# A change to a kernel

A Trainium2 kernel in Tile for eight cores. Each change is traced through the code before it is run; then its result is given, and at the end why.

## The inputs

From the reference program:

~~~python
D_MODEL = 1024
BATCH = 1
SEQ = 512
DEPTH = 1
PLE_DIM = 256
D_CONV = 512
CONV_A_WIDTH = 3
N_HEADS = 4
HEAD_K = 128
HEAD_V = 128
D_DN_K = N_HEADS * HEAD_K
D_DN_V = N_HEADS * HEAD_V
CONV_DN_WIDTH = 3
CHUNK = 64
D_FF = 4 * D_MODEL
EPS = 1e-6
SPLITS = (D_CONV, D_CONV, D_CONV, 2 * D_DN_K + D_DN_V, D_DN_V,
          N_HEADS, N_HEADS, N_HEADS, N_HEADS, D_MODEL, D_MODEL)
D_IN_PROJ = sum(SPLITS)
kernel_name = "hybrid_gated_conv_deltanet_encoder_block"
_drawn_inputs = setup_float32
def setup_float32(seed: int = 0) -> dict:
    key = jax.random.key(0)
    ks = jax.random.split(key, 24)
    L = DEPTH
    f32 = jnp.float32
    def dense(k, fan_in, fan_out):
        return jax.random.normal(k, (L, fan_in, fan_out), f32) * fan_in ** -0.5
    def gain(k, n):
        return 1.0 + 0.02 * jax.random.normal(k, (L, n), f32)
    a_log_f = jnp.log(jax.random.uniform(ks[5], (L, N_HEADS), f32, 1.0, 16.0))
    a_log_b = jnp.log(jax.random.uniform(ks[6], (L, N_HEADS), f32, 1.0, 16.0))
    def dt_bias(k):
        u = jax.random.uniform(k, (L, N_HEADS), f32)
        dt = jnp.exp(u * (jnp.log(0.1) - jnp.log(0.001)) + jnp.log(0.001))
        return dt + jnp.log(-jnp.expm1(-dt))
    return {
        "x": jax.random.normal(ks[0], (BATCH, SEQ, D_MODEL), f32),
        "p": jax.random.normal(ks[1], (DEPTH, BATCH, SEQ, PLE_DIM), f32),
        "g_mix": gain(ks[2], D_MODEL),
        "w_in": dense(ks[3], D_MODEL, D_IN_PROJ),
        "conv_a": jax.random.normal(ks[4], (L, CONV_A_WIDTH, D_CONV), f32) * CONV_A_WIDTH ** -0.5,
        "conv_qkv": jax.random.normal(ks[7], (L, CONV_DN_WIDTH, 2 * D_DN_K + D_DN_V), f32) * CONV_DN_WIDTH ** -0.5,
        "a_log_f": a_log_f,
        "a_log_b": a_log_b,
        "dt_bias_f": dt_bias(ks[8]),
        "dt_bias_b": dt_bias(ks[9]),
        "g_dn_norm": gain(ks[10], HEAD_V),
        "w_a_out": dense(ks[11], D_CONV, D_MODEL),
        "w_dn_out": dense(ks[12], D_DN_V, D_MODEL),
        "w_o": dense(ks[13], D_MODEL, D_MODEL),
        "g_ffn": gain(ks[14], D_MODEL),
        "w_ff1": dense(ks[15], D_MODEL, D_FF),
        "w_ff2": dense(ks[16], D_FF, D_MODEL),
        "g_ple": gain(ks[17], D_MODEL),
        "w_ple_gate": dense(ks[18], D_MODEL, D_MODEL),
        "w_ple_proj": dense(ks[19], PLE_DIM, D_MODEL),
        "g_final": 1.0 + 0.02 * jax.random.normal(ks[20], (D_MODEL,), f32),
    }
def setup_float32(seed=0):
    import zlib
    import numpy as np
    out = dict(_drawn_inputs(seed))
    spreads = {}
    factors = {'g_mix': 2.929,
     'a_log_f': 24.317,
     'g_dn_norm': 35.199,
     'g_ffn': 13.674,
     'g_ple': 200.0,
     'g_final': 25.949,
     'dt_bias_f': 51.32,
     'w_ple_gate': 24.48,
     'p': 8.0,
     'w_ple_proj': 8.0}
    for name, (base, spread) in spreads.items():
        noise = np.random.default_rng([zlib.crc32(name.encode()), seed]).standard_normal(out[name].shape)
        drawn = base * np.exp(spread * noise) if base else spread * noise
        out[name] = __import__('jax').numpy.asarray(drawn.astype(out[name].dtype))
    for name, factor in factors.items():
        out[name] = (out[name] * factor).astype(out[name].dtype)
    return out
def setup_inputs():
    return {k: jnp.asarray(v).astype(jnp.bfloat16) for k, v in setup_float32(0).items()}
~~~

## The kernel

This version passes the check below. Parts that the changes do not touch are left out, as marked.

~~~python
import numpy as np
import ml_dtypes
import concourse.bass as bass
import concourse.tile as tile
from concourse import mybir
BF = mybir.dt.bfloat16
F32 = mybir.dt.float32
F16 = mybir.dt.float16
SYNC = mybir.DependencyInfo(mybir.DependencyClass.Sync, mybir.DependencyReason.DATA)
NOSYNC = mybir.DependencyInfo(mybir.DependencyClass.NoSync, mybir.DependencyReason.DATA)
ACT = mybir.ActivationFunctionType
ALU = mybir.AluOpType
GROUPS = [list(range(8))]
EPS = 1e-6
def input_shard_spec():
    eight = ("core_a", "core_b", "hbm")
    return {
        "w_ff1": (None, None, eight),
        "w_ff2": (None, eight, None),
    }
def _tables():
    i = np.arange(128)
    j_, i_ = np.meshgrid(i, i, indexing="ij")
    ident = (j_ == i_).astype(np.float32)
# ... lines 25 to 28 left out
        same = (j_ // (2 * b)) == (i_ // (2 * b))
        masks.append((same & ((j_ // b) % 2 == 0) & ((i_ // b) % 2 == 1)).astype(np.float32))
    fold = ((j_ % 64) == (i_ % 64)).astype(np.float32)
    low = (j_ > i_).astype(np.float32)
# ... lines 33 to 35 left out
def kernel(tc, ins, outs):
# ... lines 37 to 40 left out
    t_bf = nc.inline_tensor(tab_bf, name="tab_bf")
    w_in = ins["w_in"][0].rearrange("(k p) c -> p k c", p=128)
    from contextlib import ExitStack
    with ExitStack() as es:
        sb = es.enter_context(tc.sbuf_pool(name="sb", bufs=1))
        pp = es.enter_context(tc.psum_pool(name="pp", bufs=1))
        def T(name, shape, dt=BF):
            return sb.tile(shape, dt, name=name)
        def TT(name, shape, dt, tag, bufs):
            return sb.tile(shape, dt, name=name, tag=tag, bufs=bufs)
        def PS(shape, dt=F32, tag="ps"):
            return pp.tile(shape, dt, name=tag, tag=tag, bufs={"ps": 3, "pq": 3, "pf": 2}[tag])
        H_PIECES = 4
        F_PIECES = ((0, 1), (2, 3), (4, 5), (6,), (7,))
        rec_e = T("rec_e", [128, 8, 6, 32])
# ... lines 56 to 60 left out
        cc = es.enter_context(tc.collective(replica_groups=GROUPS, shared_outs=shared, sems=len(shared)))
# ... lines 62 to 64 left out
        def table(name, after=()):
            p = nc.scalar.preload_act_table_set(name)
            for a in after:
                tc.add_manual_dep(p.ins, a.ins.name, NOSYNC, reason="table order")
            def use(a):
                tc.add_manual_dep(a.ins, p.ins.name, NOSYNC, reason="table order")
                return a
            return use
        with tc.manual_schedule(engines={mybir.EngineType.SP}):
# ... lines 74 to 84 left out
            ps_w = PS([128, 512], tag="pq")
            def keep_warm(n, width):
                for _ in range(n):
                    nc.tensor.matmul(ps_w[:, 0:width], lhsT=warm[:, 0:128], rhs=warm[:, 0:width], start=True, stop=True)
            keep_warm(10, 512)
            tab_ln = table("natural_log_exp_and_others")
            x_all = TT("x_all", [128, 4, 1024], BF, "s_x", 1)
            x_sb = [x_all[:, n, :] for n in range(4)]
            for n in range(4):
# ... lines 94 to 109 left out
            for i, (nm, off) in enumerate((("k", 2048), ("q", 1536), ("v", 2560))):
                wq[nm] = w_qkv[:, i]
                nc.sync.dma_start(out=wq[nm], in_=w_in[:, :, bass.ds(off + hd * 128, 128)])
                if i == 0:
                    nc.scalar.dma_start(out=w_ab[:], in_=w_in[:, :, 3584:3600])
                    nc.scalar.dma_start(out=cb[:], in_=t_bf[:])
            for i, (nm, off) in enumerate((("b", 0), ("x", 1024), ("c", 512), ("z", 3072))):
                wq[nm] = w_bxcz[:, i]
                nc.sync.dma_start(out=wq[nm], in_=w_in[:, :, bass.ds(off + hd * 128, 128)])
# ... lines 119 to 123 left out
            w_a = T("w_a", [128, 4, 1024])
            nc.sync.dma_start(out=w_a[:], in_=ins["w_a_out"][0].rearrange("(k p) c -> p k c", p=128))
            w_d = T("w_d", [128, 4, 1024])
            nc.sync.dma_start(out=w_d[:], in_=ins["w_dn_out"][0].rearrange("(k p) c -> p k c", p=128))
            x_own = T("x_own", [64, 1024])
            p_own = T("p_own", [64, 256])
# ... lines 130 to 139 left out
        ident = cp[:, 0, :]
        perm = T("perm", [128, 128])
        nc.vector.tensor_copy(perm[:], cp[:, bass.ds(dr, 1), :].rearrange("p o c -> p (o c)"))
        incl, low = cb[:, 0, :], cb[:, 1, :]
# ... lines 144 to 152 left out
        xT = TT("xT", [128, 8, 512], BF, "s_xT", 1)
        ssq = T("ssq", [128, 4], F32)
        lnx = T("lnx", [128, 4], F32)
        rx = T("rx", [128, 4], F32)
        rx_row = T("rx_row", [128, 512], F32)
        rx_loc = T("rx_loc", [128, 4], F32)
        gm = T("gm", [128, 8], F32)
        ps = PS([128, 8], BF)
        nc.tensor.transpose(ps[:], rows0[:], ident[0:8, 0:8])
        nc.vector.tensor_copy(gm[:], ps[:])
        ps = PS([128, 36], BF)
# ... lines 164 to 171 left out
        diag = T("diag", [128, 4, 3, 128], F16)
        for j in range(3):
            nc.vector.tensor_scalar(out=diag[:, 1, j, :], in0=ident, scalar1=taps[:, j, 1:2], scalar2=None, op0=ALU.mult)
        def stat(n):
            junk = TT(f"junk{n}", [128, 1024], BF, "f2k", 6)
            if n % 2 == 0:
                nc.scalar.activation(junk[:], x_sb[n], ACT.Square, accum_out=ssq[:, n:n + 1])
            else:
                nc.vector.scalar_tensor_tensor(out=junk[:], in0=x_sb[n], scalar=1.0, in1=x_sb[n],
                                               op0=ALU.mult, op1=ALU.mult, accum_out=ssq[:, n:n + 1])
        def transposes(hf):
            for k in range(8):
                ps = PS([128, 256], BF, tag=("ps", "pf")[k % 2])
                for n in range(2):
                    nc.tensor.transpose(ps[:, 128 * n:128 * n + 128], x_sb[2 * hf + n][:, 128 * k:128 * k + 128], perm[:])
                keep_warm(1, 256)
                dst = xT[:, k, 256 * hf:256 * hf + 256]
                if k % 2 == 0:
                    nc.scalar.activation(dst, ps[:], ACT.Copy, scale=gm[:, k:k + 1])
                else:
                    nc.vector.tensor_scalar(out=dst, in0=ps[:], scalar1=gm[:, k:k + 1], scalar2=None, op0=ALU.mult)
        def split(name, src, n):
            hi = T(name + "_hi", [128, n])
            nc.vector.tensor_copy(hi[:], src)
            lo = T(name + "_lo", [128, n])
            nc.vector.tensor_tensor(lo[:], src, hi[:], ALU.subtract)
            return hi, lo
        def rows_of(ps, parts, n0, n1, rhs):
            for n in range(n0, n1):
                for i, p in enumerate(parts):
                    nc.tensor.matmul(ps[:, 128 * (n - n0):128 * (n - n0) + 128], lhsT=p[:, n - n0:n - n0 + 1].to_broadcast([128, 128]),
                                     rhs=rhs, start=(i == 0), stop=(i == 1))
        ln_exp = []
        ps_l = PS([128, 4], tag="pq")
        def rstd(hf):
            hs = slice(2 * hf, 2 * hf + 2)
            tab_ln(nc.scalar.activation(lnx[:, hs], ssq[:, hs], ACT.Ln, scale=1.0 / 1024, bias=eps_t[:]))
            ln_exp.append(tab_ln(nc.scalar.activation(rx[:, hs], lnx[:, hs], ACT.Exp, scale=-0.5)))
            parts = split(f"rx{hf}", rx[:, hs], 2)
            ps = PS([128, 256], tag="pq")
            rows_of(ps, parts, 2 * hf, 2 * hf + 2, perm[:])
            nc.scalar.activation(rx_row[:, 256 * hf:256 * hf + 256], ps[:], ACT.Copy)
            for i, p in enumerate(parts):
                nc.tensor.matmul(ps_l[:, hs], lhsT=perm[:], rhs=p[:], start=(i == 0), stop=(i == 1))
        stat(0)
        transposes(0)
        stat(1)
        rstd(0)
        transposes(1)
        stat(2)
        stat(3)
        rstd(1)
        nc.vector.tensor_copy(rx_loc[:], ps_l[:])
        ps = PS([128, 16], tag="pq")
# ... lines 226 to 232 left out
        dtb = sc2[:, 1:2]
        tab_sp = table("softplus", ln_exp)
        def proj(w, lo, hi, tag):
            ps = PS([128, hi - lo], tag=tag)
            for k in range(8):
                nc.tensor.matmul(ps[:], lhsT=w[:, k, :], rhs=xT[:, k, lo:hi], start=(k == 0), stop=(k == 7))
            return ps
        act = {}
        exp_tanh = []
        def qkv(nm, t, tag, halves):
            ps = proj(wq[nm], 0, 512, tag)
            pre = T(f"pre_{nm}", [128, 514], F16)
            nc.gpsimd.memset(pre[:, 0:1], 0.0)
            nc.gpsimd.memset(pre[:, 513:514], 0.0)
            o = T(f"act_{nm}", [128, 512], F16)
            act[nm] = o
            cuts = ((0, 257), (257, 512)) if halves else ((0, 512),)
            for lo, hi in cuts:
                nc.vector.tensor_tensor(pre[:, 1 + lo:1 + hi], ps[:, lo:hi], rx_row[:, lo:hi], ALU.mult)
            cuts = ((0, 256), (256, 512)) if halves else ((0, 512),)
            for lo, hi in cuts:
                pc2 = PS([128, hi - lo], tag=tag)
                for j in range(3):
                    nc.tensor.matmul(pc2[:], lhsT=diag[:, t, j, :], rhs=pre[:, lo + j:hi + j], start=(j == 0), stop=(j == 2))
                th = TT(f"th_{nm}", [128, hi - lo], F32, "th_k" if halves else "f2k", 2 if halves else 6)
                exp_tanh.append(tab_exp(nc.scalar.activation(th[:], pc2[:], ACT.Tanh)))
                nc.vector.scalar_tensor_tensor(out=o[:, lo:hi], in0=th[:], scalar=1.0, in1=pc2[:], op0=ALU.add, op1=ALU.mult)
        ps_ab = PS([128, 4, 16], tag="pq")
# ... lines 261 to 264 left out
        ab = T("ab", [128, 4, 2], F32)
        nc.vector.tensor_tensor(ab[:], ps_ab[:, :, bass.ds(4 * dr + hd, 2, 8)],
                                rx_loc[:].unsqueeze(2).to_broadcast([128, 4, 2]), ALU.mult)
        sp_in = T("sp_in", [128, 8], F32)
        nc.vector.tensor_scalar(out=sp_in[:, 0:4], in0=ab[:, :, 1], scalar1=dtb, scalar2=None, op0=ALU.add)
        nc.vector.tensor_scalar(out=sp_in[:, 4:8], in0=ab[:, :, 0], scalar1=-1.0, scalar2=None, op0=ALU.mult)
        sp = T("sp", [128, 8], F32)
        tab_exp = table("exp_and_others", [tab_sp(nc.scalar.activation(sp[:], sp_in[:], ACT.Softplus))])
        gneg = T("gneg", [128, 4], F32)
# ... lines 274 to 278 left out
        g_parts = split("gneg", gneg[:], 4)
        gneg_f = (T("gneg_hf", [128, 4], F32), T("gneg_lf", [128, 4], F32))
        nc.vector.tensor_copy(gneg_f[0][:], g_parts[0][:])
        nc.vector.tensor_tensor(gneg_f[1][:], gneg[:], gneg_f[0][:], ALU.subtract)
        g_low = [TT(f"g_low{i}", [128, 4, 128], BF, "g_low", 2) for i in range(2)]
        ps_s = PS([128, 4, 128], tag="pq")
        for n in range(4):
            for i in range(2):
                nc.vector.tensor_scalar(out=g_low[i][:, n, :], in0=low, scalar1=gneg_f[i][:, n:n + 1], scalar2=None, op0=ALU.mult)
# ... lines 288 to 296 left out
        NT = T("NT", [128, 4, 128], F16)
        nm_all = TT("nm_all", [128, 7, 4, 128], F16, "big", 1)
        nm = [nm_all[:, l] for l in range(7)]
        P, X = [None, None], [None, None]
# ... lines 301 to 331 left out
        def lower(l):
            for g in range(2):
                ps = PS([128, 2, 128])
                for n in range(2):
                    nc.tensor.matmul(ps[:, n, :], lhsT=nm[l][:, 2 * g + n, :], rhs=X[g][:, n, :], start=True, stop=True)
                Y[g] = TT(f"Y{l}{g}", [128, 2, 128], F16, f"Y{g}", 2)
                nc.scalar.activation(Y[g][:], ps[:], ACT.Copy)
        Y = [None, None]
        lower(1)
        for l in range(1, 7):
            Yl = list(Y)
            if l < 6:
                for g in range(2):
                    ps = PS([128, 2, 128])
                    for n in range(2):
                        if g == 0:
                            nc.tensor.matmul(ps[:, n, :], lhsT=ident, rhs=X[g][:, n, :], start=True, stop=False)
                        nc.tensor.matmul(ps[:, n, :], lhsT=P[g][:, n, :], rhs=Yl[g][:, n, :], start=(g == 1), stop=True)
# ... lines 350 to 355 left out
                lower(l + 1)
            for g in range(2):
                ps = PS([128, 2, 128])
                for n in range(2):
                    nc.tensor.matmul(ps[:, n, :], lhsT=Yl[g][:, n, :], rhs=P[g][:, n, :], start=True, stop=True)
# ... lines 361 to 366 left out
        ps = PS([128, 12], tag="pq")
# ... lines 368 to 381 left out
        ps = PS([128, 4, 128], tag="pq")
# ... lines 383 to 385 left out
        ps = PS([128, 4, 128], tag="pq")
# ... lines 387 to 390 left out
        qkv("q", 0, "pq", False)
# ... lines 392 to 394 left out
        ps = PS([128, 512], tag="pq")
# ... lines 396 to 402 left out
        ps = PS([128, 512], tag="pq")
# ... lines 404 to 410 left out
        ps = PS([128, 4], tag="pq")
# ... lines 412 to 417 left out
        ps = PS([128, 512], tag="pq")
# ... lines 419 to 421 left out
        UW = T("UW", [128, 4, 256])
# ... lines 423 to 429 left out
        MT = T("MT", [128, 2, 128])
# ... lines 431 to 435 left out
        S = []
        for n in range(3):
# ... lines 438 to 442 left out
            nc.scalar.activation(s_[:], ps[:], ACT.Copy)
            S.append(s_)
        ps = PS([128, 3, 128], tag="pq")
# ... lines 446 to 460 left out
        inc = cc.remote_dma_broadcast_einops(rec_o[:], snd_o[:], remote_sem=cc.sems[1], rearrange="R p S c -> S p R c")
        cc.wait_inc(cc.sems[1], inc, acquire=[rec_o[:]])
        snd_e = T("snd_e", [128, 8, 6, 32])
        def slot(m):
            return snd_e[:, :, m, :]
        def v32(ap):
            return ap.rearrange("p (j c) -> p j c", c=32)
        def TE(name, n, dt=F32):
            return TT(name, [128, n], dt, "te", 6)
        ps = PS([128, 64], BF, tag="pf")
        nc.tensor.transpose(ps[:], rows[:], ident[0:64, 0:64])
        pc = T("pc", [128, 64], F32)
        nc.vector.tensor_copy(pc[:], ps[:])
        g_ffn, g_ple, g_dn = pc[:, 32:40], pc[:, 40:48], pc[:, 48:49]
        tapa = T("tapa", [128, 24], F32)
        nc.vector.tensor_copy(tapa[:, 0:12], pc[:, 0:12])
        nc.vector.tensor_copy(tapa[:, 12:24].rearrange("p (j h) -> p j h", h=4), pc[:, 0:12].rearrange("p (j h) -> p j h", h=4)[:, ::-1, :])
        taps_a = T("taps_a", [128, 3], F32)
        nc.vector.tensor_copy(taps_a[:], tapa[:, bass.ds(dr * 12 + hd, 3, 4)])
        for j in range(3):
            nc.gpsimd.tensor_scalar(diag[:, 3, j, :], ident, taps_a[:, j:j + 1], None, op0=ALU.mult)
        ps_b = proj(wq["b"], 0, 257, "pf")
        bsb = TE("bsb", 257)
        nc.vector.tensor_tensor(bsb[:], ps_b[:], rx_row[:, 0:257], ALU.mult)
        ps_x = proj(wq["x"], 0, 257, "pf")
        xsb = TE("xsb", 257)
        nc.vector.tensor_tensor(xsb[:], ps_x[:], rx_row[:, 0:257], ALU.mult)
        bx = T("bx", [128, 258])
        nc.gpsimd.memset(bx[:, 0:1], 0.0)
        nc.gpsimd.tensor_tensor(bx[:, 1:258], bsb[:], xsb[:], ALU.mult)
        ps_c = proj(wq["c"], 0, 256, "pf")
        csb = TE("csb", 256)
        nc.vector.tensor_tensor(csb[:], ps_c[:], rx_row[:, 0:256], ALU.mult)
        ps = PS([128, 256], tag="pf")
        for j in range(3):
            nc.tensor.matmul(ps[:], lhsT=diag[:, 3, j, :], rhs=bx[:, j:j + 256], start=(j == 0), stop=(j == 2))
        nc.vector.tensor_tensor(slot(0), v32(ps[:]), v32(csb[:]), ALU.mult)
        ps_z = proj(wq["z"], 0, 256, "pf")
        zh = TE("zh", 256)
        nc.vector.scalar_tensor_tensor(out=zh[:], in0=ps_z[:], scalar=0.5, in1=rx_row[:, 0:256], op0=ALU.mult, op1=ALU.mult)
        zt = TE("zt", 256)
        exp_tanh.append(tab_exp(nc.scalar.activation(zt[:], zh[:], ACT.Tanh)))
        nc.vector.scalar_tensor_tensor(out=slot(1), in0=v32(zt[:]), scalar=1.0, in1=v32(zh[:]), op0=ALU.add, op1=ALU.mult)
        for i, (nm_, c) in enumerate((("ga", 0), ("ga", 1), ("gd", 0), ("gd", 1))):
            ps = proj(wg[nm_][:, :, 128 * c:128 * c + 128], 0, 256, "pf")
            gh = TE(f"gh{i}", 256)
            nc.vector.tensor_tensor(gh[:], ps[:], rx_row[:, 0:256], ALU.mult)
            gt = TE(f"gt{i}", 256)
            exp_tanh.append(tab_exp(nc.scalar.activation(gt[:], gh[:], ACT.Tanh, scale=0.5)))
            nc.gpsimd.tensor_scalar(slot(2 + i), v32(gt[:]), 0.5, 0.5, op0=ALU.mult, op1=ALU.add)
        inc = cc.remote_dma_broadcast_einops(rec_e[:], snd_e[:], remote_sem=cc.sems[0], rearrange="R p S m c -> S p R m c")
        cc.wait_inc(cc.sems[0], inc, acquire=[rec_e[:]])
        def unpack(name, m, eng):
            t = T(name, [128, 4, 64])
            eng(t[:, :, 0:32], rec_e[:, 0:8:2, m, :])
            eng(t[:, :, 32:64], rec_e[:, 1:8:2, m, ::-1])
            return t
        def act_copy(o, i):
            nc.scalar.activation(o, i, ACT.Copy)
        zg = T("zg", [128, 4, 64])
        nc.vector.tensor_scalar(out=zg[:, :, 0:32], in0=rec_e[:, 0:8:2, 1, :], scalar1=g_dn, scalar2=None, op0=ALU.mult)
        got_e = nc.vector.tensor_scalar(out=zg[:, :, 32:64], in0=rec_e[:, 1:8:2, 1, ::-1], scalar1=g_dn, scalar2=None, op0=ALU.mult)
# ... lines 523 to 525 left out
        def load_after(tile_, src, dep):
            d = nc.sync.dma_start(out=tile_[:], in_=src.rearrange("(k p) c -> p k c", p=128))
            tc.add_manual_dep(d.ins, dep.ins.name, SYNC, reason="keep the queues free for the exchange")
# ... lines 529 to 534 left out
        ps = PS([128, 256])
        nc.tensor.matmul(ps[:], lhsT=ones_b[:], rhs=osq[:], start=True, stop=True)
        lno = TT("lno", [128, 256], F32, "te", 6)
        tab_ln2(nc.scalar.activation(lno[:], ps[:], ACT.Ln, scale=1.0 / 128, bias=eps_t[:]))
        ro = TT("ro", [128, 256], F32, "te", 6)
        tab_th = table("exp_and_others", [tab_ln2(nc.scalar.activation(ro[:], lno[:], ACT.Exp, scale=-0.5))])
        oz = TT("oz", [128, 4, 64], F32, "te", 6)
# ... lines 542 to 569 left out
        h1 = T("h1", [128, 8, 64], F32)
        hsq = T("hsq", [128, 8, 2, 64])
        for g in range(H_PIECES):
# ... lines 573 to 583 left out
            inc = cc.remote_dma_broadcast_einops(rec_h[g][:], s[:], remote_sem=sem_h[g], repeat="R p k c -> S p R k c")
            cc.wait_inc(sem_h[g], inc, acquire=[rec_h[g][:]])
        ps_f = [PS([128, 512], tag=("ps", "ps", "ps", "pq")[m]) for m in range(4)]
        for g in range(H_PIECES):
# ... lines 588 to 592 left out
        w_2 = TT("w_2", [128, 4, 1024], BF, "s_x", 1)
        load_after(w_2, ins["w_ff2"][0], last_h)
        w_gt = []
        for i, tag in enumerate(("s_xT", "s_g")):
            t = TT(f"w_g{i}", [128, 4, 1024], BF, tag, 1)
            load_after(t, ins["w_ple_gate"][0, 512 * i:512 * i + 512], last_h)
            w_gt.append(t)
        fa = TT("fa", [128, 4, 512], BF, "big", 1)
        for m in range(4):
            for c in range(2):
                cs = slice(256 * c, 256 * c + 256)
                r = TT(f"fr{m}", [128, 256], F32, "te", 6)
                nc.scalar.activation(r[:], ps_f[m][:, cs], ACT.Relu)
                nc.vector.tensor_tensor(fa[:, m, cs], r[:], r[:], ALU.mult)
        ps = PS([128, 65], tag="pf")
# ... lines 608 to 620 left out
        ps = PS([128, 2, 64], BF, tag="pf")
# ... lines 622 to 624 left out
        ps = PS([128, 512], tag="pf")
# ... lines 626 to 630 left out
        tail = es.enter_context(tc.manual_schedule(engines={mybir.EngineType.PE}))
# ... lines 632 to 637 left out
        for d, m in order:
# ... lines 639 to 641 left out
            if m == 3:
# ... lines 643 to 648 left out
                if j == len(F_PIECES[i]) - 1:
                    inc = cc.remote_dma_broadcast_einops(rec_f[i][:], snd_f[i][:], remote_sem=sem_f[i], rearrange="R p S k c -> S p R k c")
                    cc.wait_inc(sem_f[i], inc, acquire=[rec_f[i][:]])
        h2f = T("h2f", [128, 8, 64], F32)
        h2g = T("h2g", [128, 8, 64])
# ... lines 654 to 657 left out
        ps_m = PS([128, 1], tag="pf")
        def reduce(i):
            pcs = F_PIECES[i]
            n = len(pcs)
            ks = slice(pcs[0], pcs[-1] + 1)
            ps = PS([128, n, 64])
            nc.tensor.matmul(ps[:], lhsT=ident, rhs=h1r[:, ks], start=True, stop=False)
            for r in range(8):
                nc.tensor.matmul(ps[:], lhsT=ident, rhs=rec_f[i][:, r], start=False, stop=(r == 7))
            nc.scalar.activation(h2f[:, ks], ps[:], ACT.Copy)
            nc.vector.tensor_tensor(h2g[:, ks], h2f[:, ks], g_ple[:, ks].unsqueeze(2).to_broadcast([128, n, 64]), ALU.mult)
            nc.scalar.activation(h2s2[:, ks], h2f[:, ks].unsqueeze(2).to_broadcast([128, n, 2, 64]), ACT.Square)
            nc.vector.tensor_copy(h2b[:, ks], h2f[:, ks])
        def gate(i):
            for k in F_PIECES[i]:
                for c in range(2):
                    nc.tensor.matmul(ps_g[64 * c:64 * c + 64, :], lhsT=h2g[:, k, :], rhs=w_gt[k // 4][:, k % 4, 512 * c:512 * c + 512],
                                     start=(k == 0), stop=(k == 7))
        def square_sum(i):
            for k in F_PIECES[i]:
                nc.tensor.matmul(ps_m[:], lhsT=h2s2[:, k].rearrange("p a c -> p (a c)"), rhs=ones_b[:, 0:1], start=(k == 0), stop=(k == 7))
        def residual(i):
            for k in F_PIECES[i]:
                c = k // 4
                nc.tensor.matmul(ps_h[64 * c:64 * c + 64, 128 * (k % 4):128 * (k % 4) + 128], lhsT=h2b[:, k, :], rhs=ident, start=True, stop=True)
# ... lines 683 to 698 left out
        gate(4)
        square_sum(4)
# ... lines 701 to 717 left out
        ps = PS([128, 2])
# ... lines 719 to 726 left out
        for c in range(2):
            cs = slice(256 * c, 256 * c + 256)
            nc.vector.scalar_tensor_tensor(out=yo[:, c, :], in0=h3[:, cs], scalar=rs3[:], in1=gf[:, cs], op0=ALU.mult, op1=ALU.mult)
            inc = cc.remote_dma_broadcast_einops(rec_y[c][:], yo[:, c, :], remote_sem=sem_y[c], repeat="R p c -> S p R c")
            cc.wait_inc(sem_y[c], inc, acquire=[rec_y[c][:]])
        for c in range(2):
            for h in range(2):
# ... lines 734 to 743 left out
~~~

## The check

Each version is built for the chip and then run in the instruction-level simulator with its race detector on. The run must end, and the outputs must be finite and agree with the reference within bounds. A version can fail by a data race, a semaphore race, a deadlock, NaN or inf, wrong values, a read of memory that it has not written, or a refusal by the build. The simulator fills memory that was never written with NaN and refuses most reads of bytes that still belong to an earlier tile. Tile gives a tile its slot at its first write; tiles of one tag take their slots in the order in which the code first writes them, while other ready work may be reordered; a deadlock over slots is found when the kernel is built. The race detector takes semaphore waits and drains, with what follows from them, as order. Queue order serves between TensorE's matmuls and transposes, except in the row-tile case below; on another engine it does not order a compute instruction's write after an earlier compute instruction's read, whatever the distance. It also counts as data races, when nothing orders them, two engines on one PSUM bank and 32-partition quadrant, reads included; two matmuls from different row tiles of one tiling mode into one bank and quadrant; and two Pool instructions in which different Q7 cores both read or both write the same 16 partitions, the cores being counted from each operand's start partition. A wait on an engine's compute instruction covers its earlier compute instructions. Most reads of SBUF or PSUM bytes last written under another tensor's name are refused, padding included.

## Change 1, to the kernel above

~~~diff
--- before.py
+++ after.py
@@ -49,7 +49,7 @@
         def TT(name, shape, dt, tag, bufs):
             return sb.tile(shape, dt, name=name, tag=tag, bufs=bufs)
         def PS(shape, dt=F32, tag="ps"):
-            return pp.tile(shape, dt, name=tag, tag=tag, bufs={"ps": 3, "pq": 3, "pf": 2}[tag])
+            return pp.tile(shape, dt, name=tag, tag=tag, bufs={"ps": 4, "pq": 2, "pf": 2}[tag])
         H_PIECES = 4
         F_PIECES = ((0, 1), (2, 3), (4, 5), (6,), (7,))
         rec_e = T("rec_e", [128, 8, 6, 32])
@@ -89,6 +89,7 @@
             keep_warm(10, 512)
             tab_ln = table("natural_log_exp_and_others")
             x_all = TT("x_all", [128, 4, 1024], BF, "s_x", 1)
+            xn = TT("xn", [128, 4, 1024], F16, "s_xn", 1)
             x_sb = [x_all[:, n, :] for n in range(4)]
             for n in range(4):
                 blk = n + dr * (3 - 2 * n)
@@ -111,8 +112,8 @@
                 wq[nm] = w_qkv[:, i]
                 nc.sync.dma_start(out=wq[nm], in_=w_in[:, :, bass.ds(off + hd * 128, 128)])
                 if i == 0:
-                    nc.scalar.dma_start(out=w_ab[:], in_=w_in[:, :, 3584:3600])
-                    nc.scalar.dma_start(out=cb[:], in_=t_bf[:])
+                    nc.sync.dma_start(out=w_ab[:], in_=w_in[:, :, 3584:3600])
+                    nc.sync.dma_start(out=cb[:], in_=t_bf[:])
             for i, (nm, off) in enumerate((("b", 0), ("x", 1024), ("c", 512), ("z", 3072))):
                 wq[nm] = w_bxcz[:, i]
                 nc.sync.dma_start(out=wq[nm], in_=w_in[:, :, bass.ds(off + hd * 128, 128)])
@@ -123,7 +124,7 @@
                 nc.sync.dma_start(out=wg[nm], in_=w_in[:, :, bass.ds(off + hd * 256, 256)])
             w_a = T("w_a", [128, 4, 1024])
             nc.sync.dma_start(out=w_a[:], in_=ins["w_a_out"][0].rearrange("(k p) c -> p k c", p=128))
-            w_d = T("w_d", [128, 4, 1024])
+            w_d = TT("w_d", [128, 4, 1024], BF, "s_xn", 1)
             nc.sync.dma_start(out=w_d[:], in_=ins["w_dn_out"][0].rearrange("(k p) c -> p k c", p=128))
             x_own = T("x_own", [64, 1024])
             p_own = T("p_own", [64, 256])
@@ -138,7 +139,7 @@
             w_o = T("w_o", [128, 8, 1024])
             nc.sync.dma_start(out=w_o[:], in_=ins["w_o"][0].rearrange("(k p) c -> p k c", p=128))
         ident = cp[:, 0, :]
-        perm = T("perm", [128, 128])
+        perm = T("perm", [128, 128], F16)
         nc.vector.tensor_copy(perm[:], cp[:, bass.ds(dr, 1), :].rearrange("p o c -> p (o c)"))
         incl, low = cb[:, 0, :], cb[:, 1, :]
         fold_f = T("fold_f", [128, 128], F32)
@@ -150,12 +151,10 @@
         nc.vector.memset(half[:, 4:8], -0.5)
         eps_t = T("eps_t", [128, 1], F32)
         nc.vector.memset(eps_t[:], EPS)
-        xT = TT("xT", [128, 8, 512], BF, "s_xT", 1)
+        xT = TT("xT", [128, 8, 512], F16, "s_xT", 1)
         ssq = T("ssq", [128, 4], F32)
         lnx = T("lnx", [128, 4], F32)
         rx = T("rx", [128, 4], F32)
-        rx_row = T("rx_row", [128, 512], F32)
-        rx_loc = T("rx_loc", [128, 4], F32)
         gm = T("gm", [128, 8], F32)
         ps = PS([128, 8], BF)
         nc.tensor.transpose(ps[:], rows0[:], ident[0:8, 0:8])
@@ -181,9 +180,9 @@
                                                op0=ALU.mult, op1=ALU.mult, accum_out=ssq[:, n:n + 1])
         def transposes(hf):
             for k in range(8):
-                ps = PS([128, 256], BF, tag=("ps", "pf")[k % 2])
+                ps = PS([128, 256], F16, tag=("ps", "pf")[k % 2])
                 for n in range(2):
-                    nc.tensor.transpose(ps[:, 128 * n:128 * n + 128], x_sb[2 * hf + n][:, 128 * k:128 * k + 128], perm[:])
+                    nc.tensor.transpose(ps[:, 128 * n:128 * n + 128], xn[:, 2 * hf + n, 128 * k:128 * k + 128], perm[:])
                 keep_warm(1, 256)
                 dst = xT[:, k, 256 * hf:256 * hf + 256]
                 if k % 2 == 0:
@@ -202,26 +201,20 @@
                     nc.tensor.matmul(ps[:, 128 * (n - n0):128 * (n - n0) + 128], lhsT=p[:, n - n0:n - n0 + 1].to_broadcast([128, 128]),
                                      rhs=rhs, start=(i == 0), stop=(i == 1))
         ln_exp = []
-        ps_l = PS([128, 4], tag="pq")
-        def rstd(hf):
+        def normalize(hf):
             hs = slice(2 * hf, 2 * hf + 2)
             tab_ln(nc.scalar.activation(lnx[:, hs], ssq[:, hs], ACT.Ln, scale=1.0 / 1024, bias=eps_t[:]))
             ln_exp.append(tab_ln(nc.scalar.activation(rx[:, hs], lnx[:, hs], ACT.Exp, scale=-0.5)))
-            parts = split(f"rx{hf}", rx[:, hs], 2)
-            ps = PS([128, 256], tag="pq")
-            rows_of(ps, parts, 2 * hf, 2 * hf + 2, perm[:])
-            nc.scalar.activation(rx_row[:, 256 * hf:256 * hf + 256], ps[:], ACT.Copy)
-            for i, p in enumerate(parts):
-                nc.tensor.matmul(ps_l[:, hs], lhsT=perm[:], rhs=p[:], start=(i == 0), stop=(i == 1))
+            for n in (2 * hf, 2 * hf + 1):
+                nc.vector.tensor_scalar(out=xn[:, n, :], in0=x_sb[n], scalar1=rx[:, n:n + 1], scalar2=None, op0=ALU.mult)
         stat(0)
-        transposes(0)
         stat(1)
-        rstd(0)
-        transposes(1)
+        normalize(0)
         stat(2)
         stat(3)
-        rstd(1)
-        nc.vector.tensor_copy(rx_loc[:], ps_l[:])
+        normalize(1)
+        transposes(0)
+        transposes(1)
         ps = PS([128, 16], tag="pq")
         nc.tensor.matmul(ps[:], lhsT=ones_b[0:1, :], rhs=sc_row[:], start=True, stop=True)
         sc_all = T("sc_all", [128, 16], F32)
@@ -240,16 +233,18 @@
         act = {}
         exp_tanh = []
         def qkv(nm, t, tag, halves):
-            ps = proj(wq[nm], 0, 512, tag)
             pre = T(f"pre_{nm}", [128, 514], F16)
             nc.gpsimd.memset(pre[:, 0:1], 0.0)
             nc.gpsimd.memset(pre[:, 513:514], 0.0)
             o = T(f"act_{nm}", [128, 512], F16)
             act[nm] = o
-            cuts = ((0, 257), (257, 512)) if halves else ((0, 512),)
+            cuts = ((0, 256), (256, 512)) if halves else ((0, 512),)
             for lo, hi in cuts:
-                nc.vector.tensor_tensor(pre[:, 1 + lo:1 + hi], ps[:, lo:hi], rx_row[:, lo:hi], ALU.mult)
-            cuts = ((0, 256), (256, 512)) if halves else ((0, 512),)
+                ps = proj(wq[nm], lo, hi, tag)
+                if lo == 0:
+                    nc.scalar.activation(pre[:, 1 + lo:1 + hi], ps[:], ACT.Copy)
+                else:
+                    nc.vector.tensor_copy(pre[:, 1 + lo:1 + hi], ps[:])
             for lo, hi in cuts:
                 pc2 = PS([128, hi - lo], tag=tag)
                 for j in range(3):
@@ -262,14 +257,13 @@
             for k in range(8):
                 nc.tensor.matmul(ps_ab[:, n, :], lhsT=xT[:, k, 128 * n:128 * n + 128], rhs=w_ab[:, k, :],
                                  start=(k == 0), stop=(k == 7))
-        ab = T("ab", [128, 4, 2], F32)
-        nc.vector.tensor_tensor(ab[:], ps_ab[:, :, bass.ds(4 * dr + hd, 2, 8)],
-                                rx_loc[:].unsqueeze(2).to_broadcast([128, 4, 2]), ALU.mult)
-        sp_in = T("sp_in", [128, 8], F32)
-        nc.vector.tensor_scalar(out=sp_in[:, 0:4], in0=ab[:, :, 1], scalar1=dtb, scalar2=None, op0=ALU.add)
-        nc.vector.tensor_scalar(out=sp_in[:, 4:8], in0=ab[:, :, 0], scalar1=-1.0, scalar2=None, op0=ALU.mult)
+        sp_in = T("sp_in", [128, 2, 4], F32)
+        nc.vector.tensor_scalar(out=sp_in[:, 0], in0=ps_ab[:, :, bass.ds(4 * dr + hd + 8, 1)].rearrange("p n o -> p (n o)"),
+                                scalar1=dtb, scalar2=None, op0=ALU.add)
+        nc.vector.tensor_scalar(out=sp_in[:, 1], in0=ps_ab[:, :, bass.ds(4 * dr + hd, 1)].rearrange("p n o -> p (n o)"),
+                                scalar1=-1.0, scalar2=None, op0=ALU.mult)
         sp = T("sp", [128, 8], F32)
-        tab_exp = table("exp_and_others", [tab_sp(nc.scalar.activation(sp[:], sp_in[:], ACT.Softplus))])
+        tab_exp = table("exp_and_others", [tab_sp(nc.scalar.activation(sp[:], sp_in[:].rearrange("p a n -> p (a n)"), ACT.Softplus))])
         gneg = T("gneg", [128, 4], F32)
         nc.vector.tensor_scalar(out=gneg[:], in0=sp[:, 0:4], scalar1=nega[:], scalar2=-1.0, op0=ALU.mult, op1=ALU.mult)
         beta = T("beta", [128, 4], F32)
@@ -277,14 +271,13 @@
         nbeta = T("nbeta", [128, 4], F32)
         nc.vector.tensor_scalar(out=nbeta[:], in0=beta[:], scalar1=-1.0, scalar2=None, op0=ALU.mult)
         g_parts = split("gneg", gneg[:], 4)
-        gneg_f = (T("gneg_hf", [128, 4], F32), T("gneg_lf", [128, 4], F32))
-        nc.vector.tensor_copy(gneg_f[0][:], g_parts[0][:])
-        nc.vector.tensor_tensor(gneg_f[1][:], gneg[:], gneg_f[0][:], ALU.subtract)
         g_low = [TT(f"g_low{i}", [128, 4, 128], BF, "g_low", 2) for i in range(2)]
         ps_s = PS([128, 4, 128], tag="pq")
+        for i in range(2):
+            nc.vector.tensor_tensor(g_low[i][:], low.unsqueeze(1).to_broadcast([128, 4, 128]),
+                                    g_parts[i][:].unsqueeze(2).to_broadcast([128, 4, 128]), ALU.mult)
         for n in range(4):
             for i in range(2):
-                nc.vector.tensor_scalar(out=g_low[i][:, n, :], in0=low, scalar1=gneg_f[i][:, n:n + 1], scalar2=None, op0=ALU.mult)
                 nc.tensor.matmul(ps_s[:, n, :], lhsT=g_low[i][:, n, :], rhs=incl, start=(i == 0), stop=(i == 1))
         e_all = T("e_all", [128, 4, 128], BF)
         exp_tanh.append(tab_exp(nc.scalar.activation(e_all[:], ps_s[:], ACT.Exp)))
@@ -329,35 +322,31 @@
                 nc.tensor.matmul(ps[:, n, :], lhsT=P[g][:, n, :], rhs=ident, start=True, stop=True)
             X[g] = TT(f"X0{g}", [128, 2, 128], F16, f"X{g}", 2)
             nc.scalar.activation(X[g][:], ps[:], ACT.Copy)
-        def lower(l):
+        for l in range(1, 7):
+            Y = [None, None]
             for g in range(2):
                 ps = PS([128, 2, 128])
                 for n in range(2):
                     nc.tensor.matmul(ps[:, n, :], lhsT=nm[l][:, 2 * g + n, :], rhs=X[g][:, n, :], start=True, stop=True)
                 Y[g] = TT(f"Y{l}{g}", [128, 2, 128], F16, f"Y{g}", 2)
                 nc.scalar.activation(Y[g][:], ps[:], ACT.Copy)
-        Y = [None, None]
-        lower(1)
-        for l in range(1, 7):
-            Yl = list(Y)
             if l < 6:
                 for g in range(2):
                     ps = PS([128, 2, 128])
                     for n in range(2):
                         if g == 0:
                             nc.tensor.matmul(ps[:, n, :], lhsT=ident, rhs=X[g][:, n, :], start=True, stop=False)
-                        nc.tensor.matmul(ps[:, n, :], lhsT=P[g][:, n, :], rhs=Yl[g][:, n, :], start=(g == 1), stop=True)
+                        nc.tensor.matmul(ps[:, n, :], lhsT=P[g][:, n, :], rhs=Y[g][:, n, :], start=(g == 1), stop=True)
                     Xn = TT(f"X{l}{g}", [128, 2, 128], F16, f"X{g}", 2)
                     if g == 0:
                         nc.scalar.activation(Xn[:], ps[:], ACT.Copy)
                     else:
                         nc.vector.tensor_tensor(Xn[:], ps[:], X[g][:], ALU.add)
                     X[g] = Xn
-                lower(l + 1)
             for g in range(2):
                 ps = PS([128, 2, 128])
                 for n in range(2):
-                    nc.tensor.matmul(ps[:, n, :], lhsT=Yl[g][:, n, :], rhs=P[g][:, n, :], start=True, stop=True)
+                    nc.tensor.matmul(ps[:, n, :], lhsT=Y[g][:, n, :], rhs=P[g][:, n, :], start=True, stop=True)
                 Pn = TT(f"P{l}{g}", [128, 2, 128], F16, f"P{g}", 2)
                 nc.vector.tensor_tensor(Pn[:], ps[:], P[g][:], ALU.add)
                 P[g] = Pn
@@ -388,7 +377,7 @@
             nc.tensor.matmul(ps[:, n, :], lhsT=kT[:, 128 * n:128 * n + 128], rhs=ident, start=True, stop=True)
         nc.vector.tensor_tensor(vk[:, :, 128:256], ps[:], egc[:, 0:4].unsqueeze(2).to_broadcast([128, 4, 128]), ALU.mult)
         nc.vector.tensor_tensor(kd[:], ps[:], r2d[:].unsqueeze(2).to_broadcast([128, 4, 128]), ALU.mult)
-        qkv("q", 0, "pq", False)
+        qkv("q", 0, "pf", False)
         qT = act["q"]
         e_in = T("e_in", [128, 4, 128])
         nc.gpsimd.tensor_tensor(e_in[:], e_all[:], incl.unsqueeze(1).to_broadcast([128, 4, 128]), ALU.mult)
@@ -419,6 +408,50 @@
         rows_of(ps, split("rq", rq[:], 4), 0, 4, ident)
         rq_row = TT("rq_row", [128, 512], F32, "f2k", 6)
         nc.scalar.activation(rq_row[:], ps[:], ACT.Copy)
+        snd_e = T("snd_e", [128, 8, 6, 32])
+        def slot(m):
+            return snd_e[:, :, m, :]
+        def v32(ap):
+            return ap.rearrange("p (j c) -> p j c", c=32)
+        def TE(name, n, dt=F32):
+            return TT(name, [128, n], dt, "te", 6)
+        ps = PS([128, 64], BF, tag="pf")
+        nc.tensor.transpose(ps[:], rows[:], ident[0:64, 0:64])
+        pc = T("pc", [128, 64], F32)
+        nc.vector.tensor_copy(pc[:], ps[:])
+        g_ffn, g_ple, g_dn = pc[:, 32:40], pc[:, 40:48], pc[:, 48:49]
+        tapa = T("tapa", [128, 24], F32)
+        nc.vector.tensor_copy(tapa[:, 0:12], pc[:, 0:12])
+        nc.vector.tensor_copy(tapa[:, 12:24].rearrange("p (j h) -> p j h", h=4), pc[:, 0:12].rearrange("p (j h) -> p j h", h=4)[:, ::-1, :])
+        taps_a = T("taps_a", [128, 3], F32)
+        nc.vector.tensor_copy(taps_a[:], tapa[:, bass.ds(dr * 12 + hd, 3, 4)])
+        for j in range(3):
+            nc.gpsimd.tensor_scalar(diag[:, 3, j, :], ident, taps_a[:, j:j + 1], None, op0=ALU.mult)
+        ps_b = proj(wq["b"], 0, 257, "pf")
+        bsb = TE("bsb", 257)
+        nc.scalar.activation(bsb[:], ps_b[:], ACT.Copy)
+        ps_x = proj(wq["x"], 0, 257, "pf")
+        bx = T("bx", [128, 258])
+        nc.gpsimd.memset(bx[:, 0:1], 0.0)
+        nc.vector.tensor_tensor(bx[:, 1:258], ps_x[:], bsb[:], ALU.mult)
+        ps_c = proj(wq["c"], 0, 256, "pf")
+        csb = TE("csb", 256)
+        nc.scalar.activation(csb[:], ps_c[:], ACT.Copy)
+        ps = PS([128, 256], tag="pf")
+        for j in range(3):
+            nc.tensor.matmul(ps[:], lhsT=diag[:, 3, j, :], rhs=bx[:, j:j + 256], start=(j == 0), stop=(j == 2))
+        nc.vector.tensor_tensor(slot(0), v32(ps[:]), v32(csb[:]), ALU.mult)
+        ps_z = proj(wq["z"], 0, 256, "pf")
+        zt = TE("zt", 256)
+        exp_tanh.append(tab_exp(nc.scalar.activation(zt[:], ps_z[:], ACT.Tanh, scale=0.5)))
+        nc.vector.scalar_tensor_tensor(out=slot(1), in0=v32(zt[:]), scalar=1.0, in1=v32(ps_z[:]), op0=ALU.add, op1=ALU.mult)
+        for i, (nm_, c) in enumerate((("ga", 0), ("ga", 1), ("gd", 0), ("gd", 1))):
+            ps = proj(wg[nm_][:, :, 128 * c:128 * c + 128], 0, 256, "pf")
+            gt = TE(f"gt{i}", 256)
+            exp_tanh.append(tab_exp(nc.scalar.activation(gt[:], ps[:], ACT.Tanh, scale=0.5)))
+            nc.gpsimd.tensor_scalar(slot(2 + i), v32(gt[:]), 0.5, 0.5, op0=ALU.mult, op1=ALU.add)
+        inc = cc.remote_dma_broadcast_einops(rec_e[:], snd_e[:], remote_sem=cc.sems[0], rearrange="R p S m c -> S p R m c")
+        cc.wait_inc(cc.sems[0], inc, acquire=[rec_e[:]])
         UW = T("UW", [128, 4, 256])
         for n in range(4):
             ps = PS([128, 256])
@@ -440,7 +473,7 @@
             if n:
                 nc.tensor.matmul(ps[:], lhsT=MT[:, n - 1, :], rhs=S[-1][:], start=False, stop=True)
             s_ = T(f"S{n}", [128, 128])
-            nc.scalar.activation(s_[:], ps[:], ACT.Copy)
+            exp_tanh.append(nc.scalar.activation(s_[:], ps[:], ACT.Copy))
             S.append(s_)
         ps = PS([128, 3, 128], tag="pq")
         for n in (1, 2, 3):
@@ -460,56 +493,6 @@
                                     rq_row[:, 256 * g:256 * g + 256].rearrange("p (j c) -> p j c", c=32), ALU.mult)
         inc = cc.remote_dma_broadcast_einops(rec_o[:], snd_o[:], remote_sem=cc.sems[1], rearrange="R p S c -> S p R c")
         cc.wait_inc(cc.sems[1], inc, acquire=[rec_o[:]])
-        snd_e = T("snd_e", [128, 8, 6, 32])
-        def slot(m):
-            return snd_e[:, :, m, :]
-        def v32(ap):
-            return ap.rearrange("p (j c) -> p j c", c=32)
-        def TE(name, n, dt=F32):
-            return TT(name, [128, n], dt, "te", 6)
-        ps = PS([128, 64], BF, tag="pf")
-        nc.tensor.transpose(ps[:], rows[:], ident[0:64, 0:64])
-        pc = T("pc", [128, 64], F32)
-        nc.vector.tensor_copy(pc[:], ps[:])
-        g_ffn, g_ple, g_dn = pc[:, 32:40], pc[:, 40:48], pc[:, 48:49]
-        tapa = T("tapa", [128, 24], F32)
-        nc.vector.tensor_copy(tapa[:, 0:12], pc[:, 0:12])
-        nc.vector.tensor_copy(tapa[:, 12:24].rearrange("p (j h) -> p j h", h=4), pc[:, 0:12].rearrange("p (j h) -> p j h", h=4)[:, ::-1, :])
-        taps_a = T("taps_a", [128, 3], F32)
-        nc.vector.tensor_copy(taps_a[:], tapa[:, bass.ds(dr * 12 + hd, 3, 4)])
-        for j in range(3):
-            nc.gpsimd.tensor_scalar(diag[:, 3, j, :], ident, taps_a[:, j:j + 1], None, op0=ALU.mult)
-        ps_b = proj(wq["b"], 0, 257, "pf")
-        bsb = TE("bsb", 257)
-        nc.vector.tensor_tensor(bsb[:], ps_b[:], rx_row[:, 0:257], ALU.mult)
-        ps_x = proj(wq["x"], 0, 257, "pf")
-        xsb = TE("xsb", 257)
-        nc.vector.tensor_tensor(xsb[:], ps_x[:], rx_row[:, 0:257], ALU.mult)
-        bx = T("bx", [128, 258])
-        nc.gpsimd.memset(bx[:, 0:1], 0.0)
-        nc.gpsimd.tensor_tensor(bx[:, 1:258], bsb[:], xsb[:], ALU.mult)
-        ps_c = proj(wq["c"], 0, 256, "pf")
-        csb = TE("csb", 256)
-        nc.vector.tensor_tensor(csb[:], ps_c[:], rx_row[:, 0:256], ALU.mult)
-        ps = PS([128, 256], tag="pf")
-        for j in range(3):
-            nc.tensor.matmul(ps[:], lhsT=diag[:, 3, j, :], rhs=bx[:, j:j + 256], start=(j == 0), stop=(j == 2))
-        nc.vector.tensor_tensor(slot(0), v32(ps[:]), v32(csb[:]), ALU.mult)
-        ps_z = proj(wq["z"], 0, 256, "pf")
-        zh = TE("zh", 256)
-        nc.vector.scalar_tensor_tensor(out=zh[:], in0=ps_z[:], scalar=0.5, in1=rx_row[:, 0:256], op0=ALU.mult, op1=ALU.mult)
-        zt = TE("zt", 256)
-        exp_tanh.append(tab_exp(nc.scalar.activation(zt[:], zh[:], ACT.Tanh)))
-        nc.vector.scalar_tensor_tensor(out=slot(1), in0=v32(zt[:]), scalar=1.0, in1=v32(zh[:]), op0=ALU.add, op1=ALU.mult)
-        for i, (nm_, c) in enumerate((("ga", 0), ("ga", 1), ("gd", 0), ("gd", 1))):
-            ps = proj(wg[nm_][:, :, 128 * c:128 * c + 128], 0, 256, "pf")
-            gh = TE(f"gh{i}", 256)
-            nc.vector.tensor_tensor(gh[:], ps[:], rx_row[:, 0:256], ALU.mult)
-            gt = TE(f"gt{i}", 256)
-            exp_tanh.append(tab_exp(nc.scalar.activation(gt[:], gh[:], ACT.Tanh, scale=0.5)))
-            nc.gpsimd.tensor_scalar(slot(2 + i), v32(gt[:]), 0.5, 0.5, op0=ALU.mult, op1=ALU.add)
-        inc = cc.remote_dma_broadcast_einops(rec_e[:], snd_e[:], remote_sem=cc.sems[0], rearrange="R p S m c -> S p R m c")
-        cc.wait_inc(cc.sems[0], inc, acquire=[rec_e[:]])
         def unpack(name, m, eng):
             t = T(name, [128, 4, 64])
             eng(t[:, :, 0:32], rec_e[:, 0:8:2, m, :])
@@ -518,8 +501,8 @@
         def act_copy(o, i):
             nc.scalar.activation(o, i, ACT.Copy)
         zg = T("zg", [128, 4, 64])
-        nc.vector.tensor_scalar(out=zg[:, :, 0:32], in0=rec_e[:, 0:8:2, 1, :], scalar1=g_dn, scalar2=None, op0=ALU.mult)
-        got_e = nc.vector.tensor_scalar(out=zg[:, :, 32:64], in0=rec_e[:, 1:8:2, 1, ::-1], scalar1=g_dn, scalar2=None, op0=ALU.mult)
+        nc.vector.tensor_scalar(out=zg[:, :, 0:32], in0=rec_e[:, 0:8:2, 1, :], scalar1=g_dn, scalar2=0.5, op0=ALU.mult, op1=ALU.mult)
+        got_e = nc.vector.tensor_scalar(out=zg[:, :, 32:64], in0=rec_e[:, 1:8:2, 1, ::-1], scalar1=g_dn, scalar2=0.5, op0=ALU.mult, op1=ALU.mult)
         tab_ln2 = table("natural_log_exp_and_others", exp_tanh)
         os_ = T("os_", [128, 4, 64], F32)
         nc.vector.tensor_tensor(os_[:], rec_o[:, 0:8:2, :], rec_o[:, 1:8:2, ::-1], ALU.add)
@@ -567,6 +550,7 @@
                     nc.tensor.matmul(ps[:, mm, :], lhsT=w_d[:, k, 128 * m:128 * m + 128], rhs=yd[:, k, :], start=(k == 0), stop=(k == 3))
             nc.vector.tensor_tensor(md[:, gs], ps[:], sg[:, 1, gs], ALU.mult)
             nc.vector.tensor_tensor(mg[:, gs], md[:, gs], ma[:, gs], ALU.add)
+        es.enter_context(tc.manual_schedule(engines={mybir.EngineType.PE}))
         h1 = T("h1", [128, 8, 64], F32)
         hsq = T("hsq", [128, 8, 2, 64])
         for g in range(H_PIECES):
@@ -583,27 +567,15 @@
             nc.scalar.activation(hsq[:, gs], ps[:].unsqueeze(2).to_broadcast([128, 2, 2, 64]), ACT.Square)
             inc = cc.remote_dma_broadcast_einops(rec_h[g][:], s[:], remote_sem=sem_h[g], repeat="R p k c -> S p R k c")
             cc.wait_inc(sem_h[g], inc, acquire=[rec_h[g][:]])
-        ps_f = [PS([128, 512], tag=("ps", "ps", "ps", "pq")[m]) for m in range(4)]
-        for g in range(H_PIECES):
+        ps_f = [PS([128, 512], tag="ps") for m in range(4)]
+        def ffn1(g):
             for m in range(4):
                 for kk in range(2):
                     k = 2 * g + kk
                     nc.tensor.matmul(ps_f[m][:], lhsT=w_1[:, k, 128 * m:128 * m + 128], rhs=rec_h[g][:, :, kk, :],
                                      start=(k == 0), stop=(k == 7))
-        w_2 = TT("w_2", [128, 4, 1024], BF, "s_x", 1)
-        load_after(w_2, ins["w_ff2"][0], last_h)
-        w_gt = []
-        for i, tag in enumerate(("s_xT", "s_g")):
-            t = TT(f"w_g{i}", [128, 4, 1024], BF, tag, 1)
-            load_after(t, ins["w_ple_gate"][0, 512 * i:512 * i + 512], last_h)
-            w_gt.append(t)
-        fa = TT("fa", [128, 4, 512], BF, "big", 1)
-        for m in range(4):
-            for c in range(2):
-                cs = slice(256 * c, 256 * c + 256)
-                r = TT(f"fr{m}", [128, 256], F32, "te", 6)
-                nc.scalar.activation(r[:], ps_f[m][:, cs], ACT.Relu)
-                nc.vector.tensor_tensor(fa[:, m, cs], r[:], r[:], ALU.mult)
+        ffn1(0)
+        ffn1(1)
         ps = PS([128, 65], tag="pf")
         for k in range(8):
             nc.tensor.matmul(ps[:, 0:64], lhsT=ones_b[:], rhs=hsq[:, k, 0, :], start=(k == 0), stop=(k == 7))
@@ -628,7 +600,22 @@
                 nc.tensor.matmul(ps[64 * c:64 * c + 64, :], lhsT=pT[:, k, :], rhs=w_p[:, k, 512 * c:512 * c + 512], start=(k == 0), stop=(k == 1))
         pj = TT("pj", [128, 512], F32, "f2k", 6)
         nc.scalar.activation(pj[:], ps[:], ACT.Copy, scale=0.5)
-        tail = es.enter_context(tc.manual_schedule(engines={mybir.EngineType.PE}))
+        ffn1(2)
+        ffn1(3)
+        w_2 = TT("w_2", [128, 4, 1024], BF, "s_x", 1)
+        load_after(w_2, ins["w_ff2"][0], last_h)
+        w_gt = []
+        for i, tag in enumerate(("s_xT", "s_g")):
+            t = TT(f"w_g{i}", [128, 4, 1024], BF, tag, 1)
+            load_after(t, ins["w_ple_gate"][0, 512 * i:512 * i + 512], last_h)
+            w_gt.append(t)
+        fa = TT("fa", [128, 4, 512], BF, "big", 1)
+        for m in range(4):
+            for c in range(2):
+                cs = slice(256 * c, 256 * c + 256)
+                r = TT(f"fr{m}", [128, 256], F32, "te", 6)
+                nc.scalar.activation(r[:], ps_f[m][:, cs], ACT.Relu)
+                nc.vector.tensor_tensor(fa[:, m, cs], r[:], r[:], ALU.mult)
         order = []
         order += [(d, m) for m in range(3) for d in range(4)] + [(d, 3) for d in range(4)]
         order += [(d, m) for d in range(4, 8) for m in range(4)]
@@ -696,8 +683,8 @@
         for i in (2, 3):
             square_sum(i)
             residual(i)
+        square_sum(4)
         gate(4)
-        square_sum(4)
         residual(4)
         ms2 = T("ms2", [128, 1], F32)
         nc.vector.tensor_scalar(out=ms2[:], in0=ps_m[:], scalar1=4.0 / 1024, scalar2=rh4[:], op0=ALU.mult, op1=ALU.add)
~~~

### Trace

1. Hunks in order.
- PS: "ps" goes from 3 to 4 slots, "pq" from 3 to 2, "pf" stays at 2, so 8 banks in all.
- `xn` is declared, [128,4,1024] F16, tag "s_xn", 1 slot.
- The `w_ab` and `cb` loads move from the ACT queue to SP.
- `w_d` moves from its own tag to "s_xn", 1 slot.
- `perm` and `xT` become F16; `rx_row` and `rx_loc` go.
- `transposes` reads `xn` into F16 PSUM.
- `rstd` becomes `normalize`; the stat/normalize/transposes calls are reordered.
- `qkv`: projection per cut, plain copies out.
- `sp_in` becomes [128,2,4] and reads `ps_ab` directly.
- `g_low` is built by two broadcast multiplies; `gneg_f` goes.
- `lower` is folded back into the level loop.
- `qkv("q")` uses "pf".
- The `snd_e` block moves ahead of UW, without row scaling; `zg` gains a factor 0.5.
- The S copies join `exp_tanh`.
- PE manual schedule starts before h1; ffn1 is split in pieces; w_2, w_gt and fa come later; `square_sum(4)` precedes `gate(4)`.

2. PSUM count. One bank is 2 KiB per partition and there are 8. 4+2+2 = 8. `ps_f` asks for four "ps" tiles of [128,512] F32, one bank each, and four slots exist. Between the first ffn1 and `fa`, the printed tiles are "pf" (`PS([128, 65], tag="pf")`, `PS([128, 2, 64], BF, tag="pf")`, `PS([128, 512], tag="pf")`). None needs a fifth "ps" slot there, so that count holds as far as it is printed.

3. The "s_xn" tag: who writes first? The declaration `xn = TT("xn", [128, 4, 1024], F16, "s_xn", 1)` precedes the declaration of `w_d`. A declaration takes no slot, though; the slot is given at the first write. The printed writes are these:
- `w_d`: `nc.sync.dma_start(out=w_d[:], in_=ins["w_dn_out"]...)`, directly after its declaration, inside the SP manual schedule.
- `xn`: `nc.vector.tensor_scalar(out=xn[:, n, :], in0=x_sb[n], scalar1=rx[:, n:n + 1], ...)` in `normalize`, called far below, after `perm`, `xT`, `gm` and the stats.

4. Could an omitted line write `xn` earlier? The name exists only through this diff, so every line that uses it is an added line. Added lines with `xn` are the declaration, the transpose read and the `normalize` write (`Xn` in the level loop is another name). No write of `xn` precedes the `w_d` load. In code order `w_d` is therefore written first and `xn` second, with one slot of 4·1024·2 = 8192 bytes per partition.

5. When is the slot freed by `w_d`? Its reader is `nc.tensor.matmul(ps[:, mm, :], lhsT=w_d[:, k, 128 * m:128 * m + 128], rhs=yd[:, k, :], ...)`, in the output projection. `xn` can take the slot only after the last of these, at m = 7, k = 3. The `w_d` load itself has no input that waits for `xn`, so it takes the slot.

6. Does that matmul need `xn`? It needs `yd`. The lines that make `yd` are left out, but the printed neighbours `os_` (read from `rec_o`), `ro`, `oz` and `zg` lead into it. Independently of them, `zg` reads `rec_e`, filled from `snd_e`; `snd_e` slots 1 to 5 come from `proj(...)`, whose operand is `xT[:, k, lo:hi]`; `xT` is written only from `transposes`, which reads `xn[:, 2 * hf + n, ...]`. `rec_o` likewise descends from q, k and v, all projections of `xT`.

7. First trips by hand. SP issues x loads, weights, then `w_d`: slot 0 of "s_xn" goes to `w_d`. DVE and ACT run `stat(0)` and `stat(1)`. `normalize(0)` computes `rx[:, 0:2]`, then at n = 0 wants to write `xn[:, 0, :]`: the slot is held. `transposes(0)` at k = 0 needs `xn[:, 0, 0:128]` and stays. `xT` stays unwritten, `proj` cannot start, `snd_e` and `snd_o` are never sent, `rec_e` and `rec_o` never arrive, `yd` is not made, and `w_d` is not read and not released. The circle is xn write → release of w_d → w_d matmuls → yd → exchanges → xT → xn.

8. Could reordering open the circle, with `xn` first? Tiles of a tag are first written in code order, and other ready work may move but not that order. Nor would a larger pool help: the call passes `bufs` 1. The finding is a slot deadlock on every schedule, seen while the build schedules.

9. Could the build refuse the kernel earlier, while tracing? Operand checks follow. `transpose` has F16 `xn`, F16 `perm` and an F16 output; the Trainium skill's PSUM page says transposes write the input dtype uncast, so the dtypes agree. [128,256] F16 is 512 bytes, and 128-element runs are even and word-aligned. `xT` F16 against BF weights mixes two 2-byte dtypes, as `diag` F16 with `bx` BF does in a matmul of the printed kernel.

10. `bx` is now written by VectorE from `ps_x` and `bsb`: one PSUM input and one SBUF input, which respects the skill's rule of at most one PSUM tensor input. The `slot(1)` op reads `zt` from SBUF and `ps_z` from PSUM, again one. GpSimd keeps only SBUF operands: `v32(gt[:])`, and `ident` with `taps_a`. These are legal.

11. `ps_ab[:, :, bass.ds(4 * dr + hd + 8, 1)]`: the removed slice `bass.ds(4 * dr + hd, 2, 8)` had column 1 at +8, which fed `sp_in[:, 0:4]`. The new column matches, and with dr = 1, hd = 3 the index is 15 of 16. The rearranged `sp_in` gives [128,8], dt first.

12. Values elsewhere. `zg` takes 0.5 because slot(1) is now (tanh(z/2)+1)·z instead of that with z/2; the product is unchanged. `g_low[i]` equals `low` times the BF part of gneg, as the widened F32 copy did for i = 0; for i = 1 `g_parts[1]` is the BF remainder, which matches within rounding. The level loop gives the same Y, X and P algebra. No removed name (`rx_row`, `rx_loc`, `gneg_f`) is printed in use afterwards; omitted lines cannot be judged.

13. Space: the old `w_d` took 8 KiB and "s_xn" takes 8 KiB; `rx_row` frees 2 KiB. No growth that could refuse the build first.

14. Weighing. One certain fault is present: the single "s_xn" slot goes to `w_d`, whose readers descend from `xn`, so `xn` can never be placed. It is met while the build allots slots, before any simulation, and no earlier refusal was found in the printed lines. The forecast is a deadlock found at the build.

Verdict before the run: it deadlocks (chance of passing: 3 in 100).

### Result

The version deadlocked.

~~~text
concourse.bass_interp.DeadlockException: Deadlock detected!
Tile xn_146 (needed by I-230, InstTensorScalarPtr from kernel.py::209) is waiting for a slot of tag 's_xn' of pool 'sb' (bufs=1); all of that tag's slots are held by w_d_180.
If the tiles on a line above must be live at the same time, raise bufs= for their tag or give some of them another tag.
Core 0, ins I-241, InstMatmult from kernel.py::185 deadlocked waiting for instruction I-230, InstTensorScalarPtr from kernel.py::209 to complete in instruction I-241
Core 0, ins I-242, InstMatmult from kernel.py::185 deadlocked waiting for instruction I-231, InstTensorScalarPtr from kernel.py::209 to complete in instruction I-242
Core 0, ins I-242, InstMatmult from kernel.py::185 deadlocked waiting for instruction I-241, InstMatmult from kernel.py::185 to start in instruction I-242
Core 0, ins I-244, InstActivation from kernel.py::189 deadlocked waiting for instruction I-241, InstMatmult from kernel.py::185 to complete in instruction I-244
Core 0, ins I-244, InstActivation from kernel.py::189 deadlocked waiting for instruction I-242, InstMatmult from kernel.py::185 to complete in instruction I-244
Core 0, ins I-247, InstMatmult from kernel.py::185 deadlocked waiting for instruction I-246, InstMatmult from kernel.py::185 to start in instruction I-247
Core 0, ins I-249, InstTensorScalarPtr from kernel.py::191 deadlocked waiting for instruction I-247, InstMatmult from kernel.py::185 to complete in instruction I-249
Core 0, ins I-249, InstTensorScalarPtr from kernel.py::191 deadlocked waiting for instru
~~~

## Trying a fix

Steps 3 to 7 found this fault. The message's `xn_146`, needed by I-230, is the tile that `normalize` writes, and `w_d_180` holds the only slot of 's_xn'. I-241 and I-242 are the transposes stuck behind it. The load of `w_d` must come after the transposes in code.

~~~diff
--- before.py
+++ after.py
@@ -125,6 +125,4 @@
             w_a = T("w_a", [128, 4, 1024])
             nc.sync.dma_start(out=w_a[:], in_=ins["w_a_out"][0].rearrange("(k p) c -> p k c", p=128))
-            w_d = TT("w_d", [128, 4, 1024], BF, "s_xn", 1)
-            nc.sync.dma_start(out=w_d[:], in_=ins["w_dn_out"][0].rearrange("(k p) c -> p k c", p=128))
             x_own = T("x_own", [64, 1024])
             p_own = T("p_own", [64, 256])
@@ -216,4 +214,6 @@
         transposes(0)
         transposes(1)
+        w_d = TT("w_d", [128, 4, 1024], BF, "s_xn", 1)
+        nc.sync.dma_start(out=w_d[:], in_=ins["w_dn_out"][0].rearrange("(k p) c -> p k c", p=128))
         ps = PS([128, 16], tag="pq")
         nc.tensor.matmul(ps[:], lhsT=ones_b[0:1, :], rhs=sc_row[:], start=True, stop=True)
~~~

Now `xn` is written first and `w_d` takes the slot after the last transpose, which needs nothing from `w_d`. The shared tag and the space total stay as the change set them, and the only printed reader of `w_d` is the far later output projection. The risk is a fault that the first one hid: "pq" has only two slots, and the PE order of the tail rests partly on lines left out. Chance of passing: 82 in 100.

The patched version passed the check.

The run confirms that moving the load cures the deadlock; it was not run on a chip. The cause's "must come after the transposes in code" is too strong: after the first write of `xn` would do for the slot order, and by the same rule so would a tag of its own, if 8192 bytes more per partition were free. The patch keeps the shared slot and gives up the early load of `w_d` in the SP manual schedule.

## Why change 1 failed

The deciding rule comes from the stated check: a slot is given at the first write, and tiles of one tag are first written in code order. Before the change, `w_d = T("w_d", [128, 4, 1024])` had its own tag, and no `xn` existed. `cc.wait_inc` holds no engine here; this core's later reads and writes of `rec_e` and `rec_o` wait for the counts, and every core runs this same code. The build stops while ordering instructions, so no program exists for a chip.

The trace in hindsight. Steps 3 to 7 hold and decided it. Recounted: 4·1024·2 = 8192 bytes per partition for either tile, 4+2+2 = 8 banks, and 4+3+8 = 15 for the last `ps_ab` column. The lines that make `yd`, and part of the path from q, k and v to `rec_o`, stay left out; the `rec_e` path is printed up to the reads that fill `zg`. The patched version keeps the new `ps_ab` reads, the F16 transposes, the `bx` multiply and the bank split, so in this check those doubts close.

To carry over. When a change puts two tiles on a one-slot tag, order them by their first writes, not their declarations, and check that no use of the earlier-written tile depends on the later one; an early weight load can take the slot before a computed tile declared above it.
